# A change to a kernel

A Trainium2 kernel in Tile. Each change is traced through the code before it is run; then its result is given, and at the end why.

## The inputs

From the reference program:

~~~python
D_MODEL = 1024
BATCH = 1
SEQ = 256
DEPTH = 1
DEC_BATCH = 1
DEC_SEQ = 1024
PAST_LEN = 128
HEAD_DIM = 64
A_HEADS = 8
A_KV_HEADS = 2
A_WINDOW = 128
B_GROUPS = ((128, 1), (512, 4), (2048, 16))
B_HEADS_PER_GROUP = 4
B_HEADS = B_HEADS_PER_GROUP * len(B_GROUPS)
N_BIAS_HEADS = A_HEADS + B_HEADS
REL_BUCKETS = 32
REL_MAX_DISTANCE = 1024
D_FF = 4 * D_MODEL
A_Q = A_HEADS * HEAD_DIM
A_KV = A_KV_HEADS * HEAD_DIM
B_W = B_HEADS * HEAD_DIM
B_OUT = B_HEADS_PER_GROUP * HEAD_DIM
IN_COLS = A_Q + 2 * A_KV + 3 * B_W + 2 * D_MODEL
RMS_EPS = 1e-6
NEG_INF = -1e30
kernel_name = 'hybrid_gated_window_dilated_encoder'
_drawn_inputs = setup_inputs
def setup_inputs(seed: int = 0) -> dict:
    key = jax.random.key(seed)
    ks = jax.random.split(key, 14)
    def nrm(k, shape, scale):
        return scale * jax.random.normal(k, shape, jnp.float32)
    return {
        'x_prompt': nrm(ks[0], (BATCH, SEQ, D_MODEL), 1.0),
        'x_sample': nrm(ks[1], (DEC_BATCH, DEC_SEQ, D_MODEL), 1.0),
        'rel_bias': nrm(ks[2], (REL_BUCKETS, N_BIAS_HEADS), 0.5),
        'g_mix': 1.0 + nrm(ks[3], (DEPTH, D_MODEL), 0.05),
        'w_in': nrm(ks[4], (DEPTH, D_MODEL, IN_COLS), D_MODEL ** -0.5),
        'b_gate': nrm(ks[5], (DEPTH, 2 * D_MODEL), 0.1),
        'w_branch_a': nrm(ks[6], (DEPTH, A_Q, D_MODEL), A_Q ** -0.5),
        'w_branch_b': nrm(ks[7], (DEPTH, B_OUT, D_MODEL), B_OUT ** -0.5),
        'w_out': nrm(ks[8], (DEPTH, D_MODEL, D_MODEL), D_MODEL ** -0.5),
        'attn_sink': nrm(ks[9], (DEPTH, A_HEADS), 0.5),
        'g_mlp': 1.0 + nrm(ks[10], (DEPTH, D_MODEL), 0.05),
        'w_up': nrm(ks[11], (DEPTH, D_MODEL, D_FF), D_MODEL ** -0.5),
        'w_down': nrm(ks[12], (DEPTH, D_FF, D_MODEL), D_FF ** -0.5),
        'g_final': 1.0 + nrm(ks[13], (D_MODEL,), 0.05),
    }
def setup_inputs(seed=0):
    import zlib
    import numpy as np
    out = dict(_drawn_inputs(seed))
    spreads = {}
    factors = {'g_mix': 6.058, 'b_gate': 8.0, 'attn_sink': 8.0, 'g_mlp': 4.64}
    for name, (base, spread) in spreads.items():
        noise = np.random.default_rng([zlib.crc32(name.encode()), seed]).standard_normal(out[name].shape)
        drawn = base * np.exp(spread * noise) if base else spread * noise
        out[name] = __import__('jax').numpy.asarray(drawn.astype(out[name].dtype))
    for name, factor in factors.items():
        out[name] = (out[name] * factor).astype(out[name].dtype)
    return out
~~~

## The kernel

This version passes the check below. Parts that the changes do not touch are left out, as marked.

~~~python
from contextlib import ExitStack
import numpy as np
import concourse.bass as bass
import concourse.tile as tile
from concourse import mybir
from concourse._compat import with_exitstack
from concourse.masks import make_identity
F32 = mybir.dt.float32
F32R = mybir.dt.float32r
AF = mybir.ActivationFunctionType
ALU = mybir.AluOpType
P = 128
D = 1024
KC = D // P
# ... lines 15 to 21 left out
FF = 4 * D
# ... lines 23 to 27 left out
N_M, N_Q, N_W = 33, 8, 10
AHEAD = 1
TH = T // 2
A11, A12, S2, S3, S1, A22, S4 = range(7)
LINES = ((1, 128, 1, 0, AH, 512, 255), (1, 64, 1, AH, BH, 384, 191), (4, 64, 1, AH + BH, BH, 384, 191),
# ... lines 33 to 38 left out
HALVES = (slice(0, HD), slice(HD, P))
# ... lines 40 to 46 left out
    for step, window, same, _, _, length, zero in LINES:
# ... lines 48 to 56 left out
    tiles = []
# ... lines 58 to 78 left out
):
# ... lines 80 to 89 left out
    w_up3 = w_up[0].rearrange("(k p) n -> p k n", p=P)
# ... lines 91 to 93 left out
    small = ctx.enter_context(tc.tile_pool(name="small", bufs=4))
    slots = ctx.enter_context(tc.tile_pool(name="slots", bufs=N_M))
    psum = ctx.enter_context(tc.tile_pool(name="psum", bufs=1, space=PSUM))
    narrow, narrows = ExitStack(), []
    def slot(name, shape=(P, D), dt=F32):
        return slots.tile(list(shape), dt, name=name, tag="m", bufs=N_M)
    def wslot(name, shape=(P, D), dt=F32):
        return slots.tile(list(shape), dt, name=name, tag="w", bufs=N_W)
    def qslot(name, shape, dt=F32):
        return narrows[0].tile(list(shape), dt, name=name, tag="q", bufs=N_Q)
    def bank(tag, name=None):
        return psum.tile([P, 512], F32, name=name or tag, tag=tag, bufs={"mm": 3, "sc": 2, "pt": 2, "pv": 1}[tag])
# ... lines 106 to 130 left out
        def at(self, k, t0, n, nk=1):
# ... lines 132 to 138 left out
    def split(hi, lo, src):
        nc.scalar.activation(hi, src, AF.Copy)
        nc.vector.tensor_tensor(lo, src, hi.bitcast(F32), op=ALU.subtract)
# ... lines 142 to 147 left out
    def run(gen):
        for _ in gen:
            pass
    specs, ready = [], []
    def spec_cols(src, c):
        specs.append((src[:, :, c : c + P], (P, KC, P), wslot))
    for c in PLAIN:
        spec_cols(w_in3, OFF_G + P * c)
    for c in range(0, KC, 4):
        specs.append((w_b3[:, :, P * c : P * c + 4 * P], (P, 2, 4 * P), wslot))
    for c in range(0, KC, 2):
        specs.append((w_a3[:, :, P * c : P * c + 2 * P], (P, 4, 2 * P), wslot))
    n_out = len(specs)
    for h in range(2):
        for i in range(4):
            specs.append((w_out3[:, 2 * i : 2 * i + 2, 512 * h : 512 * h + 512], (P, 2, 512), wslot))
    specs[n_out + 2] = specs[n_out + 2][:2] + (slot,)
    taken, raws = [0], []
    def fetch():
        src, shape, _ = specs[len(raws)]
        raws.append(wslot("raw", shape))
        nc.sync.dma_start(raws[-1], src)
    def prepare(shared=False):
# ... lines 171 to 173 left out
        _, shape, make = specs[i]
        hi, lo = make("whi", shape, F32R), make("wlo", shape, F32R)
        nc.scalar.activation(hi, raws[i], AF.Copy)
        h = shape[1] // 2 if shared else shape[1]
        for eng, k in ((nc.vector, slice(0, h)), (nc.gpsimd, slice(h, shape[1]))):
            if k.start < k.stop:
                eng.tensor_tensor(lo[:, k], raws[i][:, k], hi[:, k].bitcast(F32), op=ALU.subtract)
        ready.append((hi, lo))
# ... lines 182 to 191 left out
    bg = const.tile([P, 2 * KC], F32, name="bg")
# ... lines 193 to 197 left out
    def copy(out, in_, scale=None):
        flip[0] ^= 1
        if flip[0]:
            nc.scalar.activation(out, in_, AF.Copy, scale=1.0 if scale is None else scale)
# ... lines 202 to 206 left out
    scr_b = [dram.tile([T, 2, ROW], F32, name=f"scr_b{g}_") for g in range(3)]
# ... lines 208 to 215 left out
    def line(i, make):
        h0, n, length, _ = LINES[i][3:]
        first = sum(x[5] for x in LINES[:i])
        hs = make("raw", n=2)[: BUCKETS + 1, :length]
# ... lines 220 to 222 left out
        ps = bank("mm", "line")
        nc.tensor.matmul(ps[:NH, :length], tab, hs, start=True, stop=True)
        ln = make("raw", n=2)[:NH, :length]
# ... lines 226 to 230 left out
        lines.append(wide)
        yield
    act = [[None, None] for _ in range(7)]
    hp, xn = {}, {}
    def split_steps(hi, lo, src):
        nc.scalar.activation(hi, src, AF.Copy)
        yield
        nc.vector.tensor_tensor(lo, src, hi.bitcast(F32), op=ALU.subtract)
        yield
    def halves(which, raw):
        for i in range(2):
            act[which][i] = slot("chi", (P, 2, 512), F32R), slot("clo", (P, 2, 512), F32R)
            yield from split_steps(*act[which][i], raw[i])
    def steps_of(gen, n):
        for _ in range(n):
            next(gen, None)
# ... lines 247 to 249 left out
    def turned(t, tags=("pt", "pt")):
        banks = []
        for h in range(2):
            ps = bank(tags[h], "tr")
            for i in range(4):
                k = 4 * h + i
                nc.tensor.transpose(ps[:, P * i : P * (i + 1)], xn[t][:, P * k : P * (k + 1)], ident)
            banks.append(ps.rearrange("p (i q) -> p i q", i=4))
        del xn[t]
        return banks
    def six(ps, lefts, rights, first, last, mid=None):
        seq = [x for (lh, ll), (rh, rl) in zip(lefts, rights) for x in ((rl, lh), (rh, ll), (rh, lh))]
        for i, (a, b) in enumerate(seq):
            nc.tensor.matmul(ps, a, b, start=first and i == 0, stop=last and i == len(seq) - 1,
# ... lines 264 to 266 left out
    def each(part, sub):
        hi, lo = part
        if sub is None:
            return [(hi[:, k, :], lo[:, k, :]) for k in range(KC)]
        if len(hi.shape) == 4:
            return [(hi[:, sub, k, :], lo[:, sub, k, :]) for k in range(4)]
        return [(hi[:, 4 * sub + k, :], lo[:, 4 * sub + k, :]) for k in range(4)]
    def seven(ps, which, right, sub, first=True, last=True, mid=None):
        six(ps, [left(which, k) for k in range(4)], each(right, sub), first, last, mid)
    def prompt(part, tag="pv", mid=None):
        ps = bank(tag)
        lefts = [(hp[k // 4][0][:, k % 4, :], hp[k // 4][1][:, k % 4, :]) for k in range(KC)]
        six(ps[:, :NP], lefts, each(part, None), True, True, mid)
        return ps
    def right_pair(cols, out, make=wslot):
        raw = [make("raw", (P, KC, P)) for _ in range(2)]
        for i in range(2):
            nc.sync.dma_start(raw[i], cols[i])
        yield
        b11, b21, b12, b22 = raw[0][:, :4], raw[0][:, 4:], raw[1][:, :4], raw[1][:, 4:]
        ta, tb = make("ta", (P, 2, 4, P)), make("tb", (P, 2, 4, P))
        nc.gpsimd.tensor_tensor(tb[:, 0], b12, b11, op=ALU.subtract)
        nc.gpsimd.tensor_tensor(ta[:, 1], b22, b12, op=ALU.subtract)
        nc.gpsimd.tensor_tensor(ta[:, 0], b22, tb[:, 0], op=ALU.subtract)
        nc.gpsimd.tensor_tensor(tb[:, 1], b21, ta[:, 0], op=ALU.subtract)
        yield
        for src, shape in ((raw[0], (P, KC, P)), (ta, (P, 2, 4, P)), (tb, (P, 2, 4, P)), (raw[1], (P, KC, P))):
            out.append((wslot("whi", shape, F32R), wslot("wlo", shape, F32R)))
            yield from split_steps(*out[-1], src)
    def then(*gens):
        for g in gens:
            yield from g
# ... lines 299 to 303 left out
    scr_g = [dram.tile([P, T], F32, name=f"scr_g{c}") for c in range(2 * KC)]
    scr_h = [dram.tile([P, 2, 2, 512], F32, name=f"scr_h{i}") for i in range(2)]
    shared = {}
    def load_unit(u):
# ... lines 308 to 311 left out
        if u % 2 == 0:
            kk = [slot("kk", (P, NS), F32R) for _ in range(2)]
# ... lines 314 to 318 left out
        st["q"] = [Pair(slot("q", (P, NS), F32R), None) for _ in range(2)]
# ... lines 320 to 362 left out
    def attention_b(make):
        order = [(g, i, t, tile) for i in range(2) for g in (2, 1, 0) for t, tile in enumerate(_group_tiles(g))]
        n = len(order)
        held, live, bias = {}, {}, {}
        def load(j):
            if j >= n:
                return
            g, i, t, (pieces, W, _) = order[j]
# ... lines 371 to 376 left out
        def load_v(j):
            if j >= n:
                return
            g, i, t, (pieces, W, _) = order[j]
            v = held[j][1] = make("v", (P, 2, P), n=4)
            for a, (_, _, _, ka) in enumerate(pieces):
                for k in range(W // P):
                    nc.sync.dma_start(v[:, a + k, :], values_rows(g, i, ka // P + k))
        def scores(j):
            g, i, t, (pieces, W, c0) = order[j]
            qk, _ = held[j]
# ... lines 388 to 392 left out
            for h in range(2):
                ps = bank("sc")
                rows = HALVES[h]
                for a, (p0, nq, _, _) in enumerate(pieces):
                    nc.tensor.matmul(ps[p0 : p0 + nq, :W], qk[rows, p0 : p0 + nq],
                                     qk[rows, P + P * a : P + P * a + W], start=True, stop=True)
                nc.vector.tensor_tensor_reduce(s[:, h, :W], ps[:, :W], b[:, h, :], 1.0, -3.0e38,
                                               op0=ALU.add, op1=ALU.max, accum_out=m[:, h : h + 1])
# ... lines 401 to 406 left out
        def transposes(j):
            W = order[j][3][1]
            s, o = live[j]
            pt = make("pt", (P, 4, P), n=2)
            ps = bank("pt")
# ... lines 412 to 415 left out
            copy(pt[:, :a, :], ps[:, : P * a].rearrange("p (i q) -> p i q", q=P))
            live[j] = pt, o
        def values_of(j):
            g, i, t, (pieces, W, _) = order[j]
            (pt, o), (_, v) = live.pop(j), held.pop(j)
            pv = bank("pv")
            for h in range(2):
                for a, (p0, nq, _, _) in enumerate(pieces):
                    for k in range(W // P):
                        nc.tensor.matmul(pv[p0 : p0 + nq, HD * h : HD * h + HD], pt[:, 2 * k + h, p0 : p0 + nq],
                                         v[:, a + k, HALVES[h]], start=k == 0, stop=k == W // P - 1)
            copy(o[:, : 2 * HD], pv[:, : 2 * HD])
            for p0, nq, qa, _ in pieces:
# ... lines 429 to 446 left out
    def entering():
# ... lines 448 to 451 left out
        unit0 = load_unit(0), load_bias(0, wslot)
# ... lines 453 to 463 left out
    def home(t, k):
        return (act[A11], act[A12], h21, act[A22])[2 * (t // 4) + k // 4][k % 4 // 2]
# ... lines 466 to 471 left out
    with ExitStack() as pre:
        late = pre.enter_context(tc.tile_pool(name="values", bufs=1))
        def own(name, shape, dt=F32, n=1):
            return late.tile(list(shape), dt, name=name, tag=name, bufs=n)
        xs, sds = {}, {}
        gm = slot("gm")
        NV = (512, 384)
# ... lines 479 to 482 left out
        def load_v(v, i):
            raw = v_raw[v, i] = slot("vraw", (P, 2, NV[v]))
            ks = slice(2 * i, 2 * i + 2)
            if v == 0:
                nc.sync.dma_start(raw, w_in3[:, ks, OFF_V : OFF_V + 512])
            else:
                nc.sync.dma_start(raw[:, :, :P], w_in3[:, ks, 640 : 640 + P])
                nc.sync.dma_start(raw[:, :, P:], w_in3[:, ks, OFF_V + 512 : OFF_V + 768])
        def split_v(v, i):
            if v == 0:
                hi, lo = wslot("vhi", (P, 2, 512), F32R), wslot("vlo", (P, 2, 512), F32R)
            else:
                hi, lo = own("v2", (P, 2, 384), F32R, 8), own("v2", (P, 2, 384), F32R, 8)
            split(hi, lo, v_raw.pop((v, i)))
# ... lines 497 to 503 left out
        def scale(t):
            rs = small.tile([P, 1], F32, name="rs")
            nc.vector.reciprocal(rs, sds.pop(t))
            nc.vector.scalar_tensor_tensor(xn[t], xs.pop(t), rs, gm, op0=ALU.mult, op1=ALU.mult)
        def two(name):
            return [slot(name, (P, 2, 512)) for _ in range(2)]
        def turn(t):
            if t in (0, 4):
                for x in (act[A11], act[A12]) if t == 0 else (h21, act[A22]):
# ... lines 513 to 517 left out
            banks = turned(t, ("pt", "sc"))
            yield
            jobs = []
            for h in range(2):
                if t >= 8:
                    cols = slice(P * (t - 8), P * (t - 7))
                    jobs.append((hp[h], cols, banks[h]))
                    continue
                cols = slice(P * (t % 4), P * (t % 4) + P)
                for i in range(2):
                    jobs.append((home(t, 4 * h + 2 * i), cols, banks[h][:, 2 * i : 2 * i + 2, :]))
            for (hi, _), cols, src in jobs:
                nc.scalar.activation(hi[:, :, cols], src, AF.Copy)
            for (hi, lo), cols, src in jobs:
                nc.vector.tensor_tensor(lo[:, :, cols], src, hi[:, :, cols].bitcast(F32), op=ALU.subtract)
# ... lines 533 to 535 left out
            if t == 0:
                raw[A11], raw[A12] = two("a11"), two("a12")
            if t == 4:
                raw[S1], raw[S3] = two("s1"), two("s3")
            for i in range(2):
                p0, p1 = (banks[h][:, 2 * i : 2 * i + 2, :] for h in range(2))
                if t < 4:
                    nc.scalar.activation(raw[A11][i][:, :, cols], p0, AF.Copy)
                    nc.scalar.activation(raw[A12][i][:, :, cols], p1, AF.Copy)
                else:
                    nc.vector.tensor_tensor(raw[S3][i][:, :, cols], raw[A11][i][:, :, cols], p0, op=ALU.subtract)
                    nc.vector.tensor_tensor(raw[S1][i][:, :, cols], raw[A11][i][:, :, cols],
                                            raw[S3][i][:, :, cols], op=ALU.subtract)
                    nc.vector.tensor_tensor(raw[S1][i][:, :, cols], raw[S1][i][:, :, cols], p1, op=ALU.add)
        raw = {}
        def values(t, v, ps, ks=range(KC)):
            n = NV[v]
            for k in ks:
                lh, ll = h_at(k, P * t, P)
                rh, rl = (x[:, k % 2, :] for x in v_parts[v, k // 2])
                for j, (a, b) in enumerate(((lh, rh), (lh, rl), (ll, rh))):
                    nc.tensor.matmul(ps[:, :n], a, b, start=k == 0 and j == 0, stop=k == KC - 1 and j == 2)
        def evac(t, v, ps):
# ... lines 559 to 562 left out
            else:
                nc.scalar.activation(vo, ps[:, : NV[v]], AF.Copy)
# ... lines 565 to 591 left out
        next(turns[0])
        square(1)
        scale(1)
        next(turns[0])
        split_v(0, 0)
        next(turns[1])
        split_v(0, 1)
        next(turns[1])
# ... lines 600 to 602 left out
        next(turns[0], None)
        split_v(0, 3)
        pss = [bank("mm", "v") for _ in range(2)]
        for i in range(4):
            for t in range(2):
                values(t, 0, pss[t], range(2 * i, 2 * i + 2))
            if i == 2:
                next(turns[2])
        next(turns[2])
        square(3)
        next(turns[1], None)
        scale(3)
        square(4)
        next(turns[2], None)
# ... lines 617 to 622 left out
        for t in range(2, NT):
            if t + 1 < NT:
                next(turns[t + 1])
                next(turns[t + 1])
# ... lines 627 to 630 left out
            if t + 1 < NT:
                next(turns[t + 1], None)
            if t < 6:
                split_v(1, t - 2)
            if t > 7:
                next(b0)
            ps = bank("mm", "v")
            values(t, 0, ps)
            evac(t, 0, ps)
        def more():
            for i in range(2):
                nc.vector.tensor_tensor(raw[A11][i], raw[S1][i], raw[A11][i], op=ALU.subtract)
                yield
                nc.vector.tensor_tensor(raw[A12][i], raw[A12][i], raw[A11][i], op=ALU.subtract)
                yield
            yield from b0
            for i, src in ((S2, raw[A11]), (S1, raw[S1]), (S3, raw[S3]), (S4, raw[A12])):
                yield from halves(i, src)
# ... lines 649 to 652 left out
        for t in (4, 5, 6, 7, 8, 9, 0, 1, 2, 3):
            ps = bank("mm", "v")
            values(t, 1, ps)
            steps_of(side, 3)
            evac(t, 1, ps)
        run(side)
    if True:
# ... lines 660 to 662 left out
        def stage(name, shape=(P, 512), dt=F32, n=1):
            pool = both if name in ("c", "z") else now[0]
            return pool.tile(list(shape), dt, name=name, tag=name, bufs=n)
        def store(dst, src):
            stores.append((ticks[0], dst, src))
        def flush(all_=False):
            while stores and (all_ or stores[0][0] + 1 < ticks[0]):
                nc.sync.dma_start(*stores.pop(0)[1:])
        class Rows:
            def __init__(self, dst, g, scale):
                self.dst, self.g, self.scale = dst, g, scale
            def begin(self):
                self.z = stage("long", (P, T), n=4)
# ... lines 676 to 681 left out
            def sum(self, t0, n, ps, other):
                out, a, b = self.views(t0, n, ps, other)
                nc.vector.scalar_tensor_tensor(out, a, self.scale, b, op0=ALU.mult, op1=ALU.add)
            def direct(self, t0, n, ps):
                out, a = self.views(t0, n, ps)
                nc.scalar.activation(out, a, AF.Copy, scale=self.scale)
            def store(self):
                store(self.dst, self.z)
        class Parts:
            def __init__(self, dst, scale):
                self.dst, self.scale = dst, scale
            def begin(self):
                self.z = [stage("long", (P, T), F32R, n=4) for _ in range(2)]
            def sum(self, t0, n, ps, other):
                raw = stage("raw", n=2)
                nc.vector.scalar_tensor_tensor(raw, ps, self.scale, other, op0=ALU.mult, op1=ALU.add)
                split(*(z[:, t0 : t0 + n] for z in self.z), raw)
            def direct(self, t0, n, ps):
                hi, lo = (z[:, t0 : t0 + n] for z in self.z)
                nc.scalar.activation(hi, ps[:, :n], AF.Copy, scale=self.scale)
                nc.vector.scalar_tensor_tensor(
                    lo, ps[:, :n], self.scale, hi.bitcast(F32), op0=ALU.mult, op1=ALU.subtract)
# ... lines 704 to 707 left out
        class Gate:
# ... lines 709 to 713 left out
            def sum(self, t0, n, ps, other):
                z = stage("z", n=2)
                nc.vector.tensor_tensor(z, ps, other, op=ALU.add)
                store(scr_g[self.c][:, t0 : t0 + n], z)
            def direct(self, t0, n, ps):
                z = stage("z", n=2)[:, :n]
                nc.scalar.activation(z, ps[:, :n], AF.Copy)
# ... lines 721 to 733 left out
        def pair(b, parts, cols, nxt, hooks, beside, late):
            one, two = (out_of(c) for c in cols)
            x, y = bank("mm", "x"), bank("mm", "y")
            np_ = []
            nb = right_pair([w_in3[:, :, c : c + P] for c in nxt], np_) if nxt else iter(())
            one.begin()
            seven(x, A11, parts[0], 0, last=False, mid=beside)
            c1 = stage("c", n=2)
            nc.scalar.activation(c1, x, AF.Copy, scale=one.scale)
            beside()
            steps_of(b, 2)
            seven(y, A12, parts[0], 1, mid=beside)
            one.sum(0, 512, y, c1)
            beside()
            steps_of(b, 2)
            pa = prompt(parts[0], "mm", beside)
            if not late:
                next(nb, None)
            next(hooks, None)
            one.direct(NS, NP, pa)
            beside()
            seven(x, S2, parts[1], 0, False, False, beside)
            c2 = stage("c", n=2)
            nc.scalar.activation(c2, x, AF.Copy, scale=one.scale)
            beside()
            steps_of(b, 2)
            if late:
                next(nb, None)
            z = bank("mm", "z")
            seven(z, S3, parts[1], 1, last=False, mid=beside)
            c7 = stage("c", n=2)
            nc.scalar.activation(c7, z, AF.Copy, scale=two.scale)
            two.begin()
            beside()
            next(hooks, None)
            seven(x, S1, parts[2], 0, False, False, beside)
            two.sum(512, 512, x, c7)
            beside()
            steps_of(nb, 3)
            next(hooks, None)
            seven(z, A22, parts[2], 1, False, mid=beside)
            one.sum(512, 512, z, c2)
            one.store()
            beside()
            next(hooks, None)
            seven(x, S4, parts[3], 1, False, mid=beside)
            two.direct(0, 512, x)
            beside()
            two.direct(NS, NP, prompt(parts[3], "mm", beside))
            two.store()
            beside()
            return nb, np_
        def tick():
# ... lines 787 to 789 left out
            while done_b[0] < STEPS_B and done_b[0] * (18 * (len(PAIRS) - MIXED) - 10) < STEPS_B * (n - 2):
                next(att_b, None)
# ... lines 792 to 794 left out
        for first, last, name in ((0, MIXED, "pairs"), (MIXED, len(PAIRS), "mixed")):
            with tc.tile_pool(name=name, bufs=1) as now[0]:
                if first:
                    att_b = attention_b(stage)
                for j in range(first, last):
                    if j == len(PAIRS) - 1:
                        hooks = entering()
                    else:
                        hooks = line(j, stage) if j < len(LINES) else iter(())
                    b, p = pair(b, p, PAIRS[j], PAIRS[j + 1] if j + 1 < len(PAIRS) else None, hooks, tick, first)
                run(att_b)
                flush(True)
    first_part.close()
    narrows.append(narrow.enter_context(tc.tile_pool(name="narrows", bufs=N_Q)))
    merged = {}
    if True:
        att_pool = ExitStack()
        att = att_pool.enter_context(tc.tile_pool(name="att", bufs=3))
        def a3(name, shape=(P, 2, 3 * P), n=3, dt=F32):
            return att.tile(list(shape), dt, name=name, tag=name, bufs=n)
        tiles = []
        for t in range(NT):
            s0, m = (0, 8) if t < 8 else (8, 2)
            lo, hi = max(t - 1, s0), min(t + 1, s0 + m - 1)
            tiles.append((lo, P * (hi - lo + 1), P * (lo - t + 1)))
        live, units = {}, {}
        def scores(u, t):
# ... lines 822 to 826 left out
            for h in range(2):
                ps = bank("sc")
# ... lines 829 to 831 left out
                nc.vector.tensor_tensor_reduce(
                    s[:, h, :W], ps[:, :W], bias[:, h, c0 : c0 + W], 1.0, -3.0e38,
                    op0=ALU.add, op1=ALU.max, accum_out=m[:, h : h + 1],
# ... lines 835 to 841 left out
        def transposes(u, t):
            W = tiles[t][1]
            s = live[u, t]
            pt = a3("pt", (P, 6, P), 2)
            jobs = [(b, h) for b in range(W // P) for h in range(2)]
            banks = []
            for i, (b, h) in enumerate(jobs):
                if i % 4 == 0:
                    banks.append((i, min(len(jobs), i + 4), bank("pt")))
                ps = banks[-1][2]
                nc.tensor.transpose(ps[:, P * (i % 4) : P * (i % 4) + P], s[:, h, P * b : P * b + P], ident)
            for i, e, ps in banks:
                copy(pt[:, i:e, :], ps[:, : P * (e - i)].rearrange("p (i q) -> p i q", q=P))
            live[u, t] = pt
        def values_of(u, t):
            lo, W, _ = tiles[t]
            pt = live.pop((u, t))
            v, rest = units[u][0]["v"]
            pv = bank("pv")
            for h in range(2):
                for b in range(W // P):
                    k = lo + b
                    src = v[:, k, HALVES[u // 2]] if k < 8 else rest[:, k - 8, HALVES[u // 2]]
                    nc.tensor.matmul(pv[:, HD * h : HD * h + HD], pt[:, 2 * b + h, :], src,
                                     start=b == 0, stop=b == W // P - 1)
            o = a3("o", (P, P), 4)
            copy(o, pv[:, :P])
            nc.gpsimd.dma_start(scr_o[t][:, P * u : P * u + P], o)
        def sums_a():
            sinks = nsink.unsqueeze(2).to_broadcast([P, AH, NT])
            nc.vector.tensor_tensor(nm_a, nm_a, sinks, op=ALU.subtract)
            nc.scalar.activation(nm_a, nm_a, AF.Exp)
            nc.vector.tensor_tensor(l_a, l_a, nm_a, op=ALU.add)
            nc.vector.reciprocal(l_a, l_a)
        def logits():
            for c in PLAIN:
                hi, lo = weight()
                for t0, n in BLOCKS[::2] + BLOCKS[1:2]:
                    ps = bank("mm")
                    yield from mm3(ps[:, :n], [((hi[:, k, :], lo[:, k, :]), h_at(k, t0, n)) for k in range(KC)])
                    z = wslot("gs", (P, 512))
                    copy(z[:, :n], ps[:, :n])
                    nc.sync.dma_start(scr_g[c][:, t0 : t0 + n], z[:, :n])
        def load_rows(i, t):
            r = rows_b[i, t] = wslot("r", (P, 2, 3, ROW))
# ... lines 887 to 902 left out
        def merge(i, t):
            r = rows_b.pop((i, t))
            nm, ls = r[:, :, :, 2 * HD : 2 * HD + 2], r[:, :, :, 2 * HD + 2 :]
            mm = small.tile([P, 2, 2], F32, name="mm_", tag="m")
            nc.vector.tensor_tensor(mm, nm[:, :, 0], nm[:, :, 1], op=ALU.min)
            nc.vector.tensor_tensor(mm, mm, nm[:, :, 2], op=ALU.min)
            e = small.tile([P, 2, 3, 2], F32, name="e", tag="e", bufs=2)
            nc.vector.tensor_tensor(e, mm.unsqueeze(2).to_broadcast([P, 2, 3, 2]), nm, op=ALU.subtract)
# ... lines 911 to 913 left out
            nc.vector.tensor_tensor(z[:, :, 0], z[:, :, 0], z[:, :, 1], op=ALU.add)
            nc.vector.tensor_tensor(z[:, :, 0], z[:, :, 0], z[:, :, 2], op=ALU.add)
# ... lines 916 to 925 left out
            nc.vector.tensor_tensor(m, r[:, :, 0, : 2 * HD], r[:, :, 1, : 2 * HD], op=ALU.add)
            nc.vector.tensor_tensor(m, m, r[:, :, 2, : 2 * HD], op=ALU.add)
            yield
        def merges_of(seq):
            load_rows(*seq[0])
            for n, x in enumerate(seq):
# ... lines 932 to 934 left out
                yield from merge(*x)
        rows_b = {}
    mT = Wide("mT", KC, F32, ())
    if True:
# ... lines 939 to 941 left out
        def turn_merged(t):
# ... lines 943 to 945 left out
            ps = bank("pt")
# ... lines 947 to 949 left out
            parts = []
            for j in range(2):
                hi, lo = (x.at(j, P * t, P).rearrange("p (q m) -> p q m", m=k) for x in (ob_hi, ob_lo))
                parts.append((hi, lo, ps[:, P * j : P * j + P].rearrange("p (m q) -> p q m", m=k)))
            banks_t["b", t] = parts
            for hi, _, src in parts:
                nc.scalar.activation(hi, src, AF.Copy)
        def low_b(t):
            for hi, lo, src in banks_t.pop(("b", t)):
                nc.vector.tensor_tensor(lo, src, hi.bitcast(F32), op=ALU.subtract)
# ... lines 960 to 966 left out
        def turn_a(t):
# ... lines 968 to 970 left out
            o = rows_o.pop(t)
            ps = bank("pt")
# ... lines 973 to 977 left out
            parts = [(o_hi.at(k, P * t, P, per), o_lo.at(k, P * t, P, per), p3[:, k : k + per, :])
                     for k in range(0, 4, per)]
            banks_t["a", t] = parts
            for hi, _, src in parts:
                nc.scalar.activation(hi, src, AF.Copy)
        def low_a(t):
            for hi, lo, src in banks_t.pop(("a", t)):
                nc.vector.tensor_tensor(lo, src, hi.bitcast(F32), op=ALU.subtract)
# ... lines 986 to 992 left out
        last = ExitStack()
        def tick(n):
            while done[0] * 120 < 31 * n and done[0] < 31:
                next(fill, None)
                done[0] += 1
            while done[1] * 96 < 41 * (n - 6):
                next(merges, None)
# ... lines 1000 to 1002 left out
        steps_of(fill, 6)
        for i in range(len(order) + 2):
            if i == 36:
                last.enter_context(tc.manual_schedule(engines=ALL))
# ... lines 1007 to 1010 left out
            if i < len(order):
                u, t = order[i]
                if t == 0 and u < 3:
                    units[u + 1] = load_unit(u + 1), load_bias(u + 1, lambda name, shape: a3(name, shape, 2))
                scores(u, t)
                tick(3 * i)
            else:
                next(fill)
# ... lines 1019 to 1023 left out
            if i >= len(order):
                next(fill)
# ... lines 1026 to 1030 left out
        run(merges)
# ... lines 1032 to 1034 left out
        jobs = [(x, b, c) for b in range(3) for x in "ba" for c in range(KC if x == "b" else 4)]
        jobs += [("a", b, c) for b in range(3) for c in range(4, KC)]
        sgs = {}
        def load_gate(i):
            if i < len(jobs):
# ... lines 1040 to 1045 left out
                nc.sync.dma_start(sgs[i], scr_g[c + KC * (x == "b")][:, t0 : t0 + n])
        def open_gate(i):
            if i < len(jobs):
                c = jobs[i][2] + KC * (jobs[i][0] == "b")
# ... lines 1050 to 1056 left out
        for i in range(4):
# ... lines 1058 to 1060 left out
            next(fill)
        run(fill)
# ... lines 1063 to 1071 left out
        for i, (x, b, c) in enumerate(jobs):
            t0, n = BLOCKS[b]
            if i == 40:
                last.close()
# ... lines 1076 to 1084 left out
                w_as[(5, 8, 33, 35).index(i)] = weight(0)
            elif i in (38, 40, 42, 44):
                prepare()
            hi, lo = w_bs[c // 4] if x == "b" else w_as[c // 2]
            per, src = (4, (ob_hi, ob_lo)) if x == "b" else (2, (o_hi, o_lo))
            cols = slice(P * (c % per), P * (c % per) + P)
            ps = bank("mm")
            run(mm3(ps[:, :n], [((hi[:, k, cols], lo[:, k, cols]), tuple(y.at(k, t0, n) for y in src))
                                for k in range(2 if x == "b" else 4)]))
            if (b, 0) not in mT.t:
                mT.block(b)
            m, sg = mT.at(c, t0, n), sgs.pop(i)
            if x == "b":
                nc.vector.tensor_tensor(m, ps[:, :n], sg, op=ALU.mult)
            else:
                nc.vector.tensor_tensor(sg, ps[:, :n], sg, op=ALU.mult)
                nc.vector.tensor_tensor(m, m, sg, op=ALU.add)
    att_pool.close()
    x2 = [slot(f"x2_{t}") for t in range(NT)]
    for t in range(NT):
# ... lines 1105 to 1116 stand in the diff
    def split_prompt():
        for h in range(2):
            hp[h] = slot("phi", (P, 4, NP), F32R), slot("plo", (P, 4, NP), F32R)
            split(*hp[h], hp_raw.pop(h))
    def turn_sample(t):
        half, cols = t // 4, slice(P * (t % 4), P * (t % 4) + P)
        if t % 4 == 0:
            for k in range(2):
                raws_h[half, k] = [slot("hraw", (P, 2, 512)) for _ in range(2)]
        banks = turned(t)
        yield
        for h in range(2):
            for i in range(2):
                nc.scalar.activation(raws_h[half, h][i][:, :, cols], banks[h][:, 2 * i : 2 * i + 2, :], AF.Copy)
    def combine():
        a11, a12, a21, a22 = raws_h[0, 0], raws_h[0, 1], raws_h[1, 0], raws_h[1, 1]
        s1 = [slot("s1", (P, 2, 512)) for _ in range(2)]
        s2 = [slot("s2", (P, 2, 512)) for _ in range(2)]
        combined.update({S1: s1, S2: s2, S3: a21, A22: a22, S4: a12})
        for q in (slice(0, 3 * P), slice(3 * P, 4 * P)):
            for i in range(2):
                nc.vector.tensor_tensor(s1[i][:, :, q], a21[i][:, :, q], a22[i][:, :, q], op=ALU.add)
                yield
                nc.vector.tensor_tensor(s2[i][:, :, q], s1[i][:, :, q], a11[i][:, :, q], op=ALU.subtract)
                yield
            for i in range(2):
# ... lines 1143 to 1154 stand in the diff
        late = pre.enter_context(tc.tile_pool(name="late", bufs=4))
        def lslot(name, shape=(P, D), dt=F32):
            return late.tile(list(shape), dt, name=name, tag="l4", bufs=6)
        for i in (4, 5, 6):
            specs[n_out + i] = specs[n_out + i][:2] + (lslot,)
        gm = slot("gm2")
        nc.sync.dma_start(gm, g_mlp[0].partition_broadcast(P))
        xn = {}
        p0 = []
        b0 = right_up(0, p0, slot)
        def ahead():
            yield from b0
            yield from halves(A11, raws_h[0, 0])
            yield from halves(A12, raws_h[0, 1])
        more, sums = ahead(), combine()
        for hh in range(2):
            sl = slice(512 * hh, 512 * hh + 512)
            ws = [weight(0) for _ in range(4)]
            parts = {}
            if hh:
                ctx.enter_context(tc.manual_schedule(engines=ALL))
            def part(t):
                if t >= NT:
                    return
                n = 2 if hh else KC
                mhi = [qslot("mhi", (P, n, P), F32R) if hh else slot("mhi", (P, n, P), F32R) for _ in range(KC // n)]
                mlo = slot("mlo", (P, KC, P), F32R)
                for c in range(0, KC, 2):
                    split(mhi[c // n][:, c % n : c % n + 2, :], mlo[:, c : c + 2, :], mT.at(c, P * t, P, 2))
                parts[t] = [(mhi[k // n][:, k % n, :], mlo[:, k, :]) for k in range(KC)]
            part(0)
            part(1)
            for t in range(NT):
                m = parts.pop(t)
                ps = bank("mm")
                run(mm3(ps, [(m[k], (ws[k // 2][0][:, k % 2, :], ws[k // 2][1][:, k % 2, :]))
                             for k in range(KC)]))
                if hh == 0:
                    nc.vector.tensor_tensor(x2[t][:, sl], x2[t][:, sl], ps, op=ALU.add)
# ... lines 1194 to 1196 left out
                    elif t in (6, 7):
                        next(more)
                    continue
                turning = (turn_sample if t < 9 else turn_prompt)(t - 1) if t else iter(())
                next(turning, None)
                nc.vector.tensor_tensor(x2[t][:, sl], x2[t][:, sl], ps, op=ALU.add)
                xn[t] = slot("xn", (P, D))
                ss = small.tile([P, 1], F32, name="ss")
                nc.scalar.activation(xn[t], x2[t], AF.Square, accum_out=ss)
                sd = small.tile([P, 1], F32, name="sd")
                nc.scalar.activation(sd, ss, AF.Sqrt, bias=eps, scale=1.0 / D)
                if 0 < t < 7:
                    next(more)
                steps_of(sums, (0, 1, 4)[max(t - 7, 0)])
                rs = small.tile([P, 1], F32, name="rs")
                nc.vector.reciprocal(rs, sd)
                nc.vector.scalar_tensor_tensor(xn[t], x2[t], rs, gm, op0=ALU.mult, op1=ALU.mult)
                nc.sync.dma_start(scr_x[t], x2[t])
                next(turning, None)
# ... lines 1216 to 1223 stand in the diff
    C11, C12, C21, C22 = range(4)
    TO = ((C22, C12), (C11,), (C12,), (C21, C22), (C12,), (C21,), (C11,))
    JOBS = [(n, 2 * p + i) for p in range(NG // 2) for n in range(7) for i in range(2)]
    class Down:
        def __init__(self):
            self.blocks, self.sums, self.raw, self.rights, self.lefts = {}, {}, {}, {}, {}
            self.t, self.tags, self.late, self.banks, self.rs = {}, 0, None, {}, {}
        def make(self, name, shape=(P, 2, 512), dt=F32):
            return self.late.tile(list(shape), dt, name=name, tag="l4", bufs=8)
        def block(self, g, k, h, make=wslot, queue=None):
            b = self.blocks[g, k, h] = [make("raw", (P, 2, 512)) for _ in range(2)]
            for i in range(2):
                j = 4 * g + 2 * i
                (queue or nc.sync).dma_start(b[i], w_down4[:, j : j + 2, k, 512 * h : 512 * h + 512])
        def loads(self, n, g):
            if n == 1:
                self.block(g, 1, 1, slot)
            elif n == 4:
                self.block(g, 1, 0, slot)
# ... lines 1243 to 1245 left out
        def combine(self, n, g):
            at = lambda k, h: self.blocks[g, k, h]
            if n == 0:
                self.t[g] = [slot("t1", (P, 2, 512)) for _ in range(2)]
# ... lines 1250 to 1258 left out
            for o, a, b in zip(*jobs):
                nc.gpsimd.tensor_tensor(o, a, b, op=ALU.subtract)
# ... lines 1261 to 1264 left out
        def right(self, n, g, make):
            out = []
            for src in self.source(n, g):
                hi, lo = make("dhi", (P, 2, 512), F32R), make("dlo", (P, 2, 512), F32R)
                split(hi, lo, src)
                out += [(hi[:, k, :], lo[:, k, :]) for k in range(2)]
            self.rights[n, g] = out
        def fetch(self, n, g):
            i = ORDER[n]
            raw = self.raw[n, g] = [slot("uraw", (P, 2, 512)) for _ in range(2)]
            for k in range(2):
                nc.sync.dma_start(raw[k], scr_u[g][:, i, 2 * k : 2 * k + 2, :512])
            raw.append(slot("uraw", (P, 4, P)))
            nc.sync.dma_start(raw[2], scr_u[g][:, i, :, 512:])
        def left(self, n, g, k):
            raw = self.raw[n, g][k]
            if k < 2:
                hi, lo = slot("uhi", (P, 2, 512), F32R), slot("ulo", (P, 2, 512), F32R)
            else:
                last = slot("up", (P, 2, 4, P), F32R)
                hi, lo = last[:, 0], last[:, 1]
            split(hi, lo, raw)
            self.lefts.setdefault((n, g), []).append((hi, lo))
# ... lines 1288 to 1293 left out
        def total(self, c, t):
            key, sub = ((c, t // 2), t % 2) if t < 4 else ((None, c // 2), c % 2)
            if key not in self.sums:
                self.sums[key] = slot("v", (P, 2, 512))
            return self.sums[key][:, sub, :]
# ... lines 1299 to 1302 left out
        def begin(self):
            self.block(0, 0, 0, wslot, nc.scalar)
# ... lines 1305 to 1341 left out
        def bank(self, n, t, first):
            if first and n not in (2, 3):
                tag = ("mm", "pt", "sc", "mm", "pt", "sc", "mm", "pv")[self.tags % 8]
                self.tags += 1
                self.banks[t] = bank(tag, "dn")
            return self.banks[t]
        def square(self, c, t):
            junk, row = wslot("junk", (P, 512)), self.row(c, t)
# ... lines 1350 to 1353 left out
        def spread(self, c, t):
            row = self.row(c, t)
            sq = self.sq[:, row, :]
            nc.vector.tensor_tensor(sq[:, 0:1], sq[:, 0:1], sq[:, 1:2], op=ALU.add)
            self.rs[row] = small.tile([P, 1], F32, name="sd")
            nc.scalar.activation(self.rs[row], sq[:, 0:1], AF.Sqrt, bias=eps, scale=1.0 / D)
        def scale(self, c, t):
# ... lines 1361 to 1364 left out
            nc.scalar.activation(b, b, AF.Copy, scale=rs)
# ... lines 1366 to 1368 left out
        def go(self):
            with tc.tile_pool(name="down", bufs=1) as self.late:
                for s, (n, g) in enumerate(JOBS):
                    if s == len(JOBS) - 14:
                        self.gf = wslot("gf")
# ... lines 1374 to 1377 left out
                    for t in range(5):
                        ps = self.bank(n, t, g % 2 == 0)
                        six(ps, self.rights[n, g], [self.at(n, g, t, k) for k in range(4)],
                            g % 2 == 0 and n not in (2, 3), g % 2 == 1 and n not in (1, 2))
                        next(side, None)
# ... lines 1383 to 1386 left out
                        for c in TO[n]:
                            v = self.total(c, t)
                            nc.vector.tensor_tensor(v, v, ps, op=ALU.add)
                        if g == NG - 1 and n in (3, 4):
                            self.square((C22, C12)[n - 3], t)
                        elif final is not None:
                            self.square(final, t)
                            if t:
                                self.spread(final, t - 1)
                    if final is not None:
                        self.spread(final, 4)
                        self.scale(final, 3)
                        self.scale(final, 4)
    with ExitStack() as pre:
        late = pre.enter_context(tc.tile_pool(name="stage", bufs=1))
        def stage(name, n, bufs=1):
            return late.tile([P, n], F32, name=name, tag=name, bufs=bufs)
        def relu2(out, ps):
            nc.scalar.activation(out, ps, AF.Relu)
            nc.scalar.activation(out, out, AF.Square)
# ... lines 1407 to 1438 stand in the diff
            next(hooks, None)
            seven(z, S3, parts[1], 1, last=False)
            c7 = stage("c7", 512)
# ... lines 1442 to 1464 stand in the diff
            return nb, np_
        def entering():
# ... lines 1467 to 1478 stand in the diff
        b = b0, p0
        down = Down()
        last = FF // P // 2 - 1
        for j in range(last + 1):
            b = up(j, *b, entering() if not j else down.begin() if j == last else iter(()))
    down.go()
_INS = ["x_prompt", "x_sample", "rel_bias", "g_mix", "w_in", "b_gate", "w_branch_a", "w_branch_b", "w_out",
        "attn_sink", "g_mlp", "w_up", "w_down", "g_final"]
_OUTS = [((1, NP, D), "float32"), ((1, NS, D), "float32")]
def kernel(**inputs):
    import concourse.bacc as bacc
    from concourse.bass_utils import run_bass_kernel_spmd
    nc = bacc.Bacc("TRN2", target_bir_lowering=False, num_devices=1)
    arrays, args = {}, []
    for name, a in [(n, inputs[n]) for n in _INS] + [("hot", _constants())]:
        a = np.ascontiguousarray(a)
        arrays[f"in_{name}_dram"] = a
        args.append(nc.dram_tensor(f"in_{name}_dram", a.shape, mybir.dt.from_np(a.dtype), kind="ExternalInput").ap())
    for i, (shape, dtype) in enumerate(_OUTS):
        dt = mybir.dt.from_np(np.dtype(dtype))
        args.append(nc.dram_tensor(f"out_{i}_dram", shape, dt, kind="ExternalOutput").ap())
# ... lines 1500 to 1503 left out
~~~

## The check

Each version is built for the chip and then run in the instruction-level simulator with its race detector on. The run must end, and the outputs must be finite and agree with the reference within bounds. A version can fail by a data race, a semaphore race, a deadlock, NaN or inf, wrong values, a read of memory that it has not written, or a refusal by the build. The simulator fills memory that was never written with NaN and refuses most reads of bytes that still belong to an earlier tile. Tile gives a tile its slot at its first write; tiles of one tag take their slots in the order in which the code first writes them, while other ready work may be reordered; a deadlock over slots is found when the kernel is built.

## Change 1, to the kernel above

~~~diff
--- before.py
+++ after.py
@@ -1105,12 +1105,12 @@
         nc.sync.dma_start(x2[t], x_rows(t))
     hp_raw = {}
     raws_h = {}
-    def turn_prompt(t):
+    def turn_prompt(t, tags=("pt", "pt")):
         if not hp_raw:
             for i in range(2):
                 hp_raw[i] = slot("praw", (P, 4, NP))
         cols = slice(P * (t - 8), P * (t - 7))
-        banks = turned(t)
+        banks = turned(t, tags)
         yield
         for h in range(2):
             nc.scalar.activation(hp_raw[h][:, :, cols], banks[h], AF.Copy)
@@ -1143,12 +1143,28 @@
                 nc.vector.tensor_tensor(a21[i][:, :, q], a11[i][:, :, q], a21[i][:, :, q], op=ALU.subtract)
                 yield
     combined = {}
-    def combine_last():
+    def combine_last(i):
         s2, a12 = combined[S2], combined[S4]
+        nc.vector.tensor_tensor(a12[i], a12[i], s2[i], op=ALU.subtract)
+    def second_pair(out):
+        raw = [wslot("raw", (P, KC, P)) for _ in range(2)]
         for i in range(2):
-            nc.vector.tensor_tensor(a12[i], a12[i], s2[i], op=ALU.subtract)
-            act[S4][i] = slot("chi", (P, 2, 512), F32R), slot("clo", (P, 2, 512), F32R)
-            split(*act[S4][i], a12[i])
+            nc.sync.dma_start(raw[i], w_up3[:, :, P * (2 + i) : P * (3 + i)])
+        yield
+        def parts(src):
+            out.append((wslot("whi", src.shape, F32R), wslot("wlo", src.shape, F32R)))
+            return split_steps(*out[-1], src)
+        yield from parts(raw[0])
+        b11, b21, b12, b22 = raw[0][:, :4], raw[0][:, 4:], raw[1][:, :4], raw[1][:, 4:]
+        ta, tb = wslot("ta", (P, 2, 4, P)), wslot("tb", (P, 2, 4, P))
+        nc.vector.tensor_tensor(tb[:, 0], b12, b11, op=ALU.subtract)
+        nc.vector.tensor_tensor(ta[:, 1], b22, b12, op=ALU.subtract)
+        nc.vector.tensor_tensor(ta[:, 0], b22, tb[:, 0], op=ALU.subtract)
+        yield
+        yield from parts(ta)
+        nc.vector.tensor_tensor(tb[:, 1], b21, ta[:, 0], op=ALU.subtract)
+        yield from parts(tb)
+        yield from parts(raw[1])
     def right_up(j, out, make=wslot):
         return right_pair([w_up3[:, :, c : c + P] for c in (2 * P * j, 2 * P * j + P)], out, make)
     with ExitStack() as pre:
@@ -1216,8 +1232,8 @@
                 part(t + 2)
                 steps_of(more, (1, 1, 1, 1, 1, 3, 2, 0, 0, 0)[t])
                 steps_of(sums, (2, 3)[t - 7] if 6 < t < 9 else 0)
+        run(sums)
         run(halves(S2, combined[S2]))
-        run(sums)
     narrow.close()
     NG = FF // P // 8
     ORDER = (S1, A11, S2, S3, S4, A22, A12)
@@ -1407,32 +1423,47 @@
         def relu2_sum(out, ps, other):
             nc.vector.tensor_tensor(out, ps, other, op=ALU.add)
             nc.vector.scalar_tensor_tensor(out, out, 0.0, out, op0=ALU.max, op1=ALU.mult)
+        opened = {}
+        def first_two(j, parts):
+            x, y = bank("mm", "x"), bank("pt", "y")
+            seven(x, A11, parts[0], 0, last=False)
+            c1 = stage("c1", 512)
+            nc.scalar.activation(c1, x, AF.Copy)
+            seven(y, A12, parts[0], 1)
+            opened[j] = x, y, c1
         def up(j, b, parts, hooks):
             def prompt_out(ps, dst):
                 for i, d in enumerate(dst):
                     relu2(d[:, 512:], ps[:, P * i : P * i + P])
             u = [stage(f"u{i}", TH) for i in range(7)]
             u11, u12, u22, u21 = u[A11], u[A12], u[A22], u[S3]
-            x, y, z = bank("mm", "x"), bank("pt", "y"), bank("sc", "z")
             nb = np_ = None
-            seven(x, A11, parts[0], 0, last=False)
-            c1 = stage("c1", 512)
-            nc.scalar.activation(c1, x, AF.Copy)
-            steps_of(b, 2)
-            next(hooks, None)
-            seven(y, A12, parts[0], 1)
-            relu2_sum(u11[:, :512], y, c1)
+            if j == 1:
+                x, y, c1 = opened.pop(j)
+                z = bank("sc", "z")
+            else:
+                x, y, z = bank("mm", "x"), bank("pt" if j else "sc", "y"), bank("sc", "z")
+                seven(x, A11, parts[0], 0, last=False)
+                c1 = stage("c1", 512)
+                nc.scalar.activation(c1, x, AF.Copy)
+                steps_of(b, 2)
+                next(hooks, None)
+                seven(y, A12, parts[0], 1)
+            if j > 1:
+                relu2_sum(u11[:, :512], y, c1)
             steps_of(b, 2)
             if j:
                 pa = prompt(parts[0])
             if j + 1 < FF // P // 2:
                 np_ = []
-                nb = right_up(j + 1, np_)
+                nb = right_up(j + 1, np_) if j else second_pair(np_)
                 next(nb)
             next(hooks, None)
             seven(x, S2, parts[1], 0, False, False)
             c2 = stage("c2", 512)
             nc.scalar.activation(c2, x, AF.Copy)
+            if j == 1:
+                relu2_sum(u11[:, :512], y, c1)
             if j:
                 prompt_out(pa, (u11, u21))
             steps_of(b, 2)
@@ -1442,23 +1473,34 @@
             nc.scalar.activation(c7, z, AF.Copy)
             next(hooks, None)
             seven(x, S1, parts[2], 0, False, False)
+            if not j:
+                steps_of(nb, 2)
             relu2_sum(u22[:, :512], x, c7)
             next(hooks, None)
-            if nb:
+            if j and nb:
                 steps_of(nb, 3)
             seven(z, A22, parts[2], 1, False)
-            relu2_sum(u21[:, :512], z, c2)
+            if j:
+                relu2_sum(u21[:, :512], z, c2)
             next(hooks, None)
+            if not j:
+                first_two(1, np_)
+                next(hooks, None)
+                relu2_sum(u11[:, :512], y, c1)
+                relu2_sum(u21[:, :512], z, c2)
             seven(x, S4, parts[3], 1, False)
             relu2(u12[:, :512], x)
             next(hooks, None)
             if not j:
+                steps_of(nb, 1)
                 prompt_out(prompt(parts[0]), (u11, u21))
-            prompt_out(prompt(parts[3]), (u12, u22))
-            nc.gpsimd.tensor_tensor(u[S1], u21, u22, op=ALU.add)
-            nc.gpsimd.tensor_tensor(u[S2], u[S1], u11, op=ALU.subtract)
-            nc.gpsimd.tensor_tensor(u[S3], u11, u21, op=ALU.subtract)
-            nc.gpsimd.tensor_tensor(u[S4], u12, u[S2], op=ALU.subtract)
+                steps_of(nb, 2)
+            prompt_out(prompt(parts[3], "pv" if j else "mm"), (u12, u22))
+            join = nc.gpsimd if j else nc.vector
+            join.tensor_tensor(u[S1], u21, u22, op=ALU.add)
+            join.tensor_tensor(u[S2], u[S1], u11, op=ALU.subtract)
+            join.tensor_tensor(u[S3], u11, u21, op=ALU.subtract)
+            join.tensor_tensor(u[S4], u12, u[S2], op=ALU.subtract)
             for i in (A11, S1, A22, S2, S3, A12, S4):
                 nc.sync.dma_start(scr_u[j // 4][:, i, j % 4, :], u[i])
             next(hooks, None)
@@ -1467,12 +1509,15 @@
             run(halves(S3, combined[S3]))
             yield
             run(turn_prompt(9))
+            combine_last(0)
+            yield
             run(halves(S1, combined[S1]))
             yield
             run(halves(A22, combined[A22]))
             yield
-            combine_last()
-            yield
+            yield
+            combine_last(1)
+            run(halves(S4, combined[S4]))
             yield
             split_prompt()
             yield
~~~

### Trace

1. The diff, hunk by hunk.
 - `turn_prompt` gains `tags` (default `("pt","pt")`) and passes it to `turned`.
 - `combine_last(i)` keeps only the subtraction for one `a12[i]`. The split into `act[S4]` leaves it.
 - `second_pair(out)` is new: two `raw` loads, the `ta`/`tb` differences on Vector, and four splits, all on tag "w" (`N_W` = 10).
 - `run(sums)` moves before `run(halves(S2, ...))`.
 - `first_two(j, parts)` is new: `x` on "mm", `y` on "pt", and `c1 = stage("c1", 512)`.
 - `up` changes: at j = 0, `y` moves to "sc", `relu2_sum` for u11 and u21 moves later, `first_two(1, np_)` goes between, `prompt(parts[3])` uses "mm", and the joins go to Vector. At j = 1 the opened x, y and c1 are used.
 - `entering` changes: `combine_last(0)` joins stage 2, one bare `yield` is added, and S4 is split in stage 6.

2. `turn_prompt(t, tags)`. Both callers, `turn_prompt(t - 1)` in the loop and `turn_prompt(9)`, leave the default. The banks are as before. Closed.

3. `run(sums)` before `halves(S2)`. `combine` is the writer of `s2`, and `halves(S2)` reads it. Every write of s2 stands in front of its read. `S3`, `S1` and `A22` are split later, in `entering`. Closed.

4. `second_pair` by hand. `next(nb)` issues the two DMAs and stops. `steps_of(nb, 2)` does hi and lo of raw[0]. `steps_of(nb, 1)` computes tb[:,0], ta[:,1] and ta[:,0]. `steps_of(nb, 2)` does hi and lo of ta. At that point `np_` holds two entries. In `up(1)`, `steps_of(b, 2)` writes tb[:,1] and splits tb, and the `steps_of(b, 2)` after `c2` splits raw[1]. parts[2] is first read by `seven(x, S1, ...)` and parts[3] by `seven(x, S4, ...)`, both later. The order (raw0, ta, tb, raw1) equals that of `right_pair`. Shapes (P, 8, P) and (P, 2, 4, P) suit `each`. All operands are SBUF on Vector or Scalar, which is legal.

5. "w" slots in `up(0)`. b0 was made with `slot` for raw, ta and tb, so only its 8 whi/wlo tiles hold "w". Two `raw` tiles of `second_pair` make 10. whi/wlo of raw[0] need two more, and parts[1] has its last read in `seven(z, S3, ...)`, which precedes `steps_of(nb, 2)`. ta and tb need two, and parts[2] ends at `seven(z, A22, ...)`. whi/wlo of ta need two, and parts[0] ends at `prompt(parts[0])`, just before. Exactly ten are held, with free-pool allocation. Closed on that allocation.

6. PSUM banks in `up(0)`. "sc" has 2 buffers: y and z. "mm" has 3: x, the x of `first_two`, and the final prompt bank. "pt" has 2: the transposes of `turn_prompt(9)` are evacuated in hook 2, before `first_two` takes one. In `up(1)`, z on "sc" takes the bank of y or z once `relu2_sum` has read it. No bank is held for ever by this list alone.

7. Hook counting at j = 0. The `next(hooks, None)` calls come (1) after c1, (2) before S2, (3) before S3, (4) before S1, (5) after `relu2_sum(u22...)`, (6) after A22, (7) inside `if not j:` after `first_two`, (8) after u12, (9) after the stores to `scr_u`. `entering` gives: 1 halves(S3); 2 turn_prompt(9) and combine_last(0); 3 halves(S1); 4 halves(A22); 5 the bare yield; 6 combine_last(1) and halves(S4); 7 split_prompt. Each S-operand is split before its `seven`, and hp is split before `prompt(parts[0])`. The data order is right.

8. Stage "c1". `def stage(name, n, bufs=1)` makes a tile with `tag=name, bufs=bufs`, so "c1" has one slot. In `up(0)` the first c1 is written after `seven(x, A11, ...)`. Its only reader at j = 0 is `relu2_sum(u11[:, :512], y, c1)`, which stands after `first_two(1, np_)` and after hook 7. `first_two` itself runs `c1 = stage("c1", 512)` and `nc.scalar.activation(c1, x, AF.Copy)`. Is the second c1 written while the first still awaits its reader? Yes. The Scalar copy must wait for the release of the first tile, and that release needs the Vector add of `relu2_sum`.

9. Can that Vector add run first? Its inputs are y (A11 and A12 of up(0), finished long before) and the first c1, so the data do not hinder it. What stands ahead of it on Vector? Hook 7 is `split_prompt`, which calls `split(*hp[h], hp_raw.pop(h))` twice: `nc.scalar.activation(hi, src, AF.Copy)`, then `nc.vector.tensor_tensor(lo, src, hi.bitcast(F32), ...)`. In code order Scalar therefore has: copy into the second c1, hi of phi 0, hi of phi 1. Vector has: lo of phi 0, lo of phi 1, then the add that reads the first c1.

10. May the scheduler lift the add over the lo subtractions? At `hh` = 1 the code did `ctx.enter_context(tc.manual_schedule(engines=ALL))` on the outer `ctx`, which stays open to the end, unlike `last`, which has `last.close()`. The definition of `ALL` is left out, but its name and use fix every engine to the written order. In that written order the hi copies cannot pass a blocked c1 copy and the add cannot pass a blocked lo subtraction.

11. The cycle closes: the second c1 copy (Scalar) waits for the first c1's release, so for the Vector add; the add is behind lo of phi 0; lo of phi 0 waits for hi of phi 0 on Scalar; and that is behind the second c1 copy. No schedule that keeps the written order breaks it.

12. Other staging tiles. c2 at j = 0 is read by `relu2_sum(u21...)` before j = 1 writes its own. At j = 1, `relu2_sum(u11...)` after c2 reads the opened c1, and the next c1 is written only at j = 2. Those close; only the c1 pair at j = 0 overlaps.

13. The joins on Vector at j = 0 read SBUF tiles of one shape with the same start partition and write SBUF. They are legal.

14. Weighing. Operand readiness, "w" slots and banks all come out. The one-buffer "c1" with two live tiles, with split_prompt between the second write and the first tile's reader, gives a cross-engine cycle over a slot, found at build. The remaining doubt is the left-out `ALL`: with free reordering of Vector the add could go first. The forecast is a slot deadlock between Scalar and Vector at j = 0.

Verdict before the run: it deadlocks (chance of passing: 7 in 100).

### Result

The version deadlocked.

~~~text
DeadlockException: Deadlock detected!
Tile c1_9927 (needed by I-9928, InstActivation from kernel.py::1431) is waiting for a slot of tag 'c1' (without tag= or offset=, a tile's tag is its name) of pool 'stage' (bufs=1); all of that tag's slots are held by c1_9791.
If the tiles on a line above must be live at the same time, raise bufs= for their tag or give some of them another tag.
  line 1545, in kernel: with tile.TileContext(nc) as tc:
~~~

## Trying a fix

Steps 8 to 11 found this. In the message, `c1_9927` is the copy at line 1431, in `first_two`, and `c1_9791` is `up(0)`'s tile in the only slot of `stage`. The opened copy needs storage of its own, which keeps the early matmuls and the delayed sum.

~~~diff
--- before.py
+++ after.py
@@ -1428,5 +1428,5 @@
             x, y = bank("mm", "x"), bank("pt", "y")
             seven(x, A11, parts[0], 0, last=False)
-            c1 = stage("c1", 512)
+            c1 = stage("c1_next", 512)
             nc.scalar.activation(c1, x, AF.Copy)
             seven(y, A12, parts[0], 1)
~~~

The opened copy no longer waits for `relu2_sum`, so Scalar reaches the `split_prompt` copies and Vector follows. The new tag adds 2 KiB per partition, taking the printed `stage` tiles from 23.5 to 25.5 KiB. Pool `down` takes 32 KiB with the same long-lived pools, so space should suffice. Recounted "w" tiles peak at ten and "m" tiles stay within 33. A slot or bank cycle resting on left-out lines remains the main doubt. Chance of passing: 86 in 100.

The patched version passed the check.

The run confirms that the renamed tag removes this deadlock and that the added staging tile fits; it was not run on a chip. It cures the fault and keeps the change whole, giving up 2 KiB per partition. "the only slot of `stage`" is false: the message gives one slot to tag "c1", and the pool has other tags. The 23.5 KiB rests on the left-out `T`, likely 1280. Two buffers for "c1" would be another mend.

## Why change 1 failed

The message gives the rule: a one-buffer tag cannot hold two tiles that must be live together.

In the kernel before the change, `relu2_sum(u11[:, :512], y, c1)` read each `c1` directly after `seven(y, A12, ...)` and the steps beside it, before any other `c1` was written.

After the change, `up(0)`'s `c1` still awaits `relu2_sum` when `first_two` writes the second `c1`, and `split_prompt` stands between that write and the sum. The message names no engine cycle, so the one of steps 9 to 11 stays likely.

On a chip. The build stops while the instructions are being ordered, so no program exists and nothing reaches a chip.

The trace in hindsight. Step 8 decided it, with steps 9 to 11 giving the cycle. Recounts agree that `split_prompt` is the seventh stage of `entering`, and that ten "w" slots are held in `up(0)`: two raw, two of raw[0], ta and tb, two of ta, two of parts[3]. Step 10 rested on the left-out definition of `ALL`, and step 5 on how slots are handed out. The result settles that the scheduler did not get the add ahead of the second copy. The pass of the patched version settles, for the simulator, that the "w" slots, banks and hook order of steps 4 to 7 hold. One detail of step 9 is false: `y` holds the A12 product alone, and the A11 product reaches the sum through `x` and the first `c1`. The cycle does not depend on it.

To carry over. When a change moves a tile's last reader behind code that writes another tile of the same one-buffer tag, check whether that reader can still run before the second write, counting what the written order puts ahead of it on its engine.
